# A change to a kernel

A Trainium2 kernel in Tile. Each change is traced through the code before it is run; then its result is given, and at the end why.

## The inputs

From the reference program:

~~~python
D_MODEL = 1024
BATCH = 1
SEQ = 256
DEPTH = 2
N_HEADS_MLA = 8
MLA_QK_NOPE = 64
MLA_QK_ROPE = 32
MLA_V = 64
MLA_Q_RANK = 768
MLA_KV_RANK = 256
MLA_QK = MLA_QK_NOPE + MLA_QK_ROPE
N_HEADS_SB = 8
SB_HEAD = 64
N_HEADS_MOBA = 8
MOBA_HEAD = 64
MOBA_BLOCK = 256
MOBA_TOPK = 3
MOBA_Q_CHUNK = 32
Q_BLOCK = 128
ROPE_THETA = 500000.0
PARTIAL_ROPE_DIM = MOBA_HEAD // 4
D_FF = 4 * D_MODEL
N_BRANCH = 3
EPS = 1e-6
NEG_INF = -1e30
W_MLA = N_HEADS_MLA * MLA_V
W_SB = N_HEADS_SB * SB_HEAD
W_MOBA = N_HEADS_MOBA * MOBA_HEAD
IN_SPLITS = (MLA_Q_RANK, MLA_KV_RANK, MLA_QK_ROPE, 3 * W_SB, 3 * W_MOBA, N_BRANCH * D_MODEL)
D_IN = sum(IN_SPLITS)
SPLIT_POINTS = [int(v) for v in np.cumsum(IN_SPLITS)[:-1]]
kernel_name = "hybrid_mla_stickbreak_moba_adaln"
_drawn_inputs = setup_inputs
def setup_inputs(seed: int = 0) -> dict:
    key = jax.random.key(seed)
    ks = jax.random.split(key, 24)
    f32 = jnp.float32
    def nrm(k, shape, fan_in):
        return jax.random.normal(k, shape, f32) * (fan_in ** -0.5)
    def gain(k, shape):
        return 1.0 + 0.02 * jax.random.normal(k, shape, f32)
    L = DEPTH
    return {
        "x": jax.random.normal(ks[0], (BATCH, SEQ, D_MODEL), f32),
        "c": jax.random.normal(ks[1], (BATCH, D_MODEL), f32),
        "positions": jnp.broadcast_to(jnp.arange(SEQ, dtype=jnp.int32)[None, :], (BATCH, SEQ)),
        "w_ada": nrm(ks[2], (L, D_MODEL, 6 * D_MODEL), D_MODEL),
        "b_ada": 0.02 * jax.random.normal(ks[3], (L, 6 * D_MODEL), f32),
        "norm1_g": gain(ks[4], (L, D_MODEL)),
        "norm2_g": gain(ks[5], (L, D_MODEL)),
        "w_in": nrm(ks[6], (L, D_MODEL, D_IN), D_MODEL),
        "q_norm_g": gain(ks[7], (L, MLA_Q_RANK)),
        "w_uq": nrm(ks[8], (L, MLA_Q_RANK, N_HEADS_MLA * MLA_QK), MLA_Q_RANK),
        "kv_norm_g": gain(ks[9], (L, MLA_KV_RANK)),
        "w_ukv": nrm(ks[10], (L, MLA_KV_RANK, N_HEADS_MLA * (MLA_QK_NOPE + MLA_V)), MLA_KV_RANK),
        "w_o_mla": nrm(ks[11], (L, W_MLA, D_MODEL), W_MLA),
        "w_o_sb": nrm(ks[12], (L, W_SB, D_MODEL), W_SB),
        "w_o_moba": nrm(ks[13], (L, W_MOBA, D_MODEL), W_MOBA),
        "w_out": nrm(ks[14], (L, D_MODEL, D_MODEL), D_MODEL),
        "w_ff1": nrm(ks[15], (L, D_MODEL, D_FF), D_MODEL),
        "w_ff2": nrm(ks[16], (L, D_FF, D_MODEL), D_FF),
        "final_norm_g": gain(ks[17], (D_MODEL,)),
    }
def setup_inputs(seed=0):
    import zlib
    import numpy as np
    out = dict(_drawn_inputs(seed))
    spreads = {}
    factors = {'norm1_g': 5.169, 'norm2_g': 2.8, 'q_norm_g': 8.0, 'kv_norm_g': 8.0, 'final_norm_g': 2.905}
    for name, (base, spread) in spreads.items():
        noise = np.random.default_rng([zlib.crc32(name.encode()), seed]).standard_normal(out[name].shape)
        drawn = base * np.exp(spread * noise) if base else spread * noise
        out[name] = __import__('jax').numpy.asarray(drawn.astype(out[name].dtype))
    for name, factor in factors.items():
        out[name] = (out[name] * factor).astype(out[name].dtype)
    return out
~~~

## The kernel

This version passes the check below.

~~~python
import math
from contextlib import ExitStack
import numpy as np
import concourse.bass as bass
import concourse.tile as tile
from concourse import mybir
from concourse._compat import with_exitstack
F32 = mybir.dt.float32
F32R = mybir.dt.float32r
BF = mybir.dt.bfloat16
I32 = mybir.dt.int32
AF = mybir.ActivationFunctionType
OP = mybir.AluOpType
AX = mybir.AxisListType
L = 2
D = 1024
S = 256
KT = D // 128
EPS = 1e-6
NEG = -1e30
TWO_PI = 2.0 * math.pi
PI_SAFE = 3.1415925
MAGIC = 12582912.0
C_ONE, C_INV, C_SEL = 0, 128, 130
C_E = 131
C_ID, C_RM, C_RB, C_U, C_MSM, C_MSB = 131, 259, 387, 515, 643, 771
C_W = 899
WS, WB, AHEAD = 3, 3, 2
ADA_V0, ADA_V1 = False, False
@with_exitstack
def trunk(ctx, tc, xT, cT, pos, consts, vecs, gfin, wada, win, wkpe, wuq, wukv, wo, wout, wff1, wff2, out):
    nc = tc.nc
    cpool = ctx.enter_context(tc.tile_pool(name="const", bufs=1))
    wpool = ctx.enter_context(tc.tile_pool(name="w", bufs=1))
    big = ctx.enter_context(tc.tile_pool(name="big", bufs=1))
    work = ctx.enter_context(tc.tile_pool(name="work", bufs=1))
    psum = ctx.enter_context(tc.tile_pool(name="psum", bufs=1, space=bass.MemoryType.PSUM))
    def mmps(name):
        return psum.tile([128, 2, 256], F32, name=name, tag="mm", bufs=3)
    def atps(name):
        return psum.tile([128, 2, 512], F32, name=name, tag="at", bufs=2)
    def msps(name):
        return psum.tile([128, 512], F32, name=name, tag="ms", bufs=1)
    def slot(name, dt=F32, shape=(128, 8, 256)):
        return big.tile(list(shape), dt, name=name, tag="slot", bufs=8)
    def t512(name, dt=F32):
        return work.tile([128, 2, 256], dt, name=name, tag="t512", bufs=4)
    def t768(name):
        return work.tile([128, 2, 384], F32, name=name, tag="t768", bufs=4)
    def t256(name):
        return work.tile([128, 256], F32, name=name, tag="t256", bufs=5)
    cst = cpool.tile([128, C_W], F32, name="cst")
    x = cpool.tile([128, KT, S], F32, name="x")
    ct = cpool.tile([128, KT], F32, name="ct")
    vec = cpool.tile([128, L, 72], F32, name="vec")
    gf = cpool.tile([128, KT], F32, name="gf")
    posi = work.tile([128, S], I32, name="posi", tag="t256", bufs=5)
    nc.sync.dma_start(ct, cT)
    nc.sync.dma_start(posi, bass.AP(tensor=pos.tensor, offset=pos.offset, ap=[[0, 128], [1, S]]))
    ident = cst[:, C_ID:C_ID + 128]
    rot_m = cst[:, C_RM:C_RM + 128]
    rot_b = cst[:, C_RB:C_RB + 128]
    upper = cst[:, C_U:C_U + 128]
    ones = cst[:, C_ONE:C_ONE + 128]
    msk = cpool.tile([128, 3, 128], BF, name="msk")
    ident_b, mask_sm, mask_sb = (msk[:, i, :] for i in range(3))
    neg_ones = cpool.tile([128, 128], F32, name="neg_ones")
    sel = cst[:, C_SEL:C_SEL + 1]
    def bc(ap):
        return ap[:, None, :].to_broadcast([128, 2, ap.shape[-1]])
    tab = cpool.tile([128, 4, S], F32, name="tab")
    cosm, cosb, sinm, sinb = (tab[:, i, :] for i in range(4))
    def table_angles():
        posf = t256("posf")
        nc.vector.tensor_copy(posf, posi)
        c1 = 6.28125
        c2 = np.array([TWO_PI - c1], np.float32).view(np.uint32)
        c2 = float((c2 & np.uint32(0xFFFFF000)).view(np.float32)[0])
        c3 = TWO_PI - c1 - c2
        ang = wpool.tile([128, 4, S], F32, name="ang", tag="wh", bufs=WB)
        n = wpool.tile([128, 4, S], F32, name="turns", tag="wl", bufs=WB)
        for i in range(4):
            nc.vector.tensor_scalar(ang[:, i, :], posf, cst[:, C_INV + i % 2:C_INV + i % 2 + 1], None, op0=OP.mult)
        nc.vector.tensor_scalar(n[:, 0:2, :], ang[:, 0:2, :], 1.0 / TWO_PI, 0.25, op0=OP.mult, op1=OP.add)
        nc.vector.tensor_scalar(n[:, 2:4, :], ang[:, 2:4, :], 1.0 / TWO_PI, None, op0=OP.mult)
        nc.vector.tensor_scalar(n, n, MAGIC, None, op0=OP.add)
        nc.vector.tensor_scalar(n, n, MAGIC, None, op0=OP.subtract)
        for c in (c1, c2, c3):
            nc.vector.scalar_tensor_tensor(ang, n, -c, ang, op0=OP.mult, op1=OP.add)
        nc.vector.tensor_scalar(ang[:, 0:2, :], ang[:, 0:2, :], math.pi / 2, None, op0=OP.add)
        nc.vector.tensor_scalar(ang, ang, PI_SAFE, -PI_SAFE, op0=OP.min, op1=OP.max)
        return ang
    joint = "natural_log_exp_and_others"
    tc.keep_in_program_order(nc.scalar.preload_act_table_set(joint))
    def sigmoid(dst, src, tmp):
        nc.scalar.activation(tmp, src, AF.Abs)
        nc.scalar.activation(tmp, tmp, AF.Exp, scale=-1.0)
        nc.scalar.activation(tmp, tmp, AF.Ln, bias=1.0)
        nc.vector.scalar_tensor_tensor(tmp, src, 0.0, tmp, op0=OP.min, op1=OP.subtract)
        nc.scalar.activation(dst, tmp, AF.Exp)
    csil = cpool.tile([128, KT], F32, name="csil")
    ctmp = cpool.tile([128, KT], F32, name="ctmp")
    sigmoid(csil, ct, ctmp)
    nc.vector.tensor_mul(csil, csil, ct)
    c32 = cpool.tile([128, KT, 32], F32, name="c32")
    nc.vector.tensor_copy(c32, csil[:, :, None].to_broadcast([128, KT, 32]))
    tc.no_sync_barrier()
    class Job:
        def __init__(self, src, f, parts, raw=False):
            self.src, self.f, self.parts, self.raw = src, f, parts, raw
    jobs = []
    side = []
    state = {"dma": 0, "split": 0}
    PIECES = 4
    def fetch(i):
        job = jobs[i]
        job.ws = wpool.tile([128, 2048], F32, name="ws", tag="ws", bufs=WS)
        o = 0
        for src in (job.src if isinstance(job.src, list) else [job.src]):
            n = src.shape[-1]
            nc.sync.dma_start(job.ws[:, o:o + n], src)
            o += n
            yield
    def fetch_to(i):
        while state["dma"] <= min(i, len(jobs) - 1):
            for _ in fetch(state["dma"]):
                pass
            state["dma"] += 1
    def split_piece():
        i, pc = divmod(state["split"], PIECES)
        if i >= len(jobs):
            return
        job = jobs[i]
        if job.raw:
            state["split"] += PIECES
            return
        if pc == 0:
            job.wh = wpool.tile([128, 2048], F32R, name="wh", tag="wh", bufs=WB)
            job.wl = wpool.tile([128, 2048], F32R, name="wl", tag="wl", bufs=WB)
        n = job.f // PIECES
        a = slice(pc * n, pc * n + n)
        nc.scalar.activation(job.wh[:, a], job.ws[:, a], AF.Copy)
        nc.vector.tensor_sub(job.wl[:, a], job.ws[:, a], job.wh[:, a].bitcast(F32))
        state["split"] += 1
    def split_to(i, pc):
        while state["split"] < min(PIECES * i + pc, PIECES * len(jobs)):
            split_piece()
    def pump():
        for g in list(side[:2]):
            if g[1] > 0:
                g[1] -= 1
                continue
            try:
                g[1] = next(g[0])
            except StopIteration:
                side.remove(g)
    def drain():
        while side:
            pump()
    def spawn(g):
        side.append([g, 0])
    def run(i):
        job = jobs[i]
        fetch_to(i + WS - 1)
        n = len(job.parts)
        split_to(i, PIECES)
        for j, part in enumerate(job.parts):
            split_to(i + AHEAD, PIECES * j // n + 1)
            part(*((job.ws,) if job.raw else (job.wh, job.wl)))
            split_to(i + AHEAD, PIECES * (j + 1) // n)
            pump()
    def split(dh, dl, src):
        nc.scalar.activation(dh, src, AF.Copy)
        nc.vector.tensor_sub(dl, src, dh.bitcast(F32))
    mods = [cpool.tile([128, 48], F32, name=f"mod{l}") for l in range(L)]
    ada_ws = {}
    def ada_fetch(l, chunk, halves=(0, 1)):
        for half in halves:
            t = slot("adaw")
            nc.sync.dma_start(t, wada[l, 2 * chunk + half].rearrange("p (k s) -> p k s", s=256))
            ada_ws[l, chunk, half] = t
    ada_ps = {}
    def ada_mm(l, chunk, alt=False):
        ps = mmps("adaps").rearrange("p a b -> p (a b)") if alt else msps("adaps")
        for half in range(2):
            ws = ada_ws.pop((l, chunk, half)).rearrange("p k s -> p (k s)")
            for i in range(4):
                nc.tensor.matmul(ps[32 * i:32 * i + 32, :], c32[:, 4 * half + i, :],
                                 ws[:, i * 512:(i + 1) * 512], start=half == 0, stop=half == 1,
                                 tile_position=(0, 32 * i))
        ada_ps[l, chunk] = ps
    def ada_acc(l, chunk):
        acc = work.tile([128, 512], F32, name="adaacc", tag="t512", bufs=4)
        nc.scalar.activation(acc, ada_ps[l, chunk], AF.Copy)
        ada_ps[l, chunk] = acc
    def ada_col(l, chunk, pick):
        acc = ada_ps[l, chunk]
        pc = mmps("adacol").rearrange("p a b -> p (a b)")
        for j in range(4):
            nc.tensor.matmul(pc[:, j:j + 1], acc[:, j * 128:(j + 1) * 128], pick, start=True, stop=True)
        ada_ps[l, chunk] = pc
    def ada_add(l, chunk):
        s = slice(4 * chunk, 4 * chunk + 4)
        nc.vector.tensor_add(mods[l][:, s], ada_ps.pop((l, chunk))[:, :4], vec[:, l, s])
    def ada_fin(l, chunk):
        ada_acc(l, chunk)
        ada_col(l, chunk, sel)
        ada_add(l, chunk)
    def ada_jobs(l, chunk, vec_engine):
        def part(half):
            def go(ws):
                if vec_engine:
                    if half == 0:
                        ada_ps[l, chunk] = work.tile([128, 512], F32, name="adav", tag="t512", bufs=4)
                    acc = ada_ps[l, chunk]
                    for i in range(4):
                        c = csil[:, 4 * half + i:4 * half + i + 1]
                        w = ws[:, i * 512:(i + 1) * 512]
                        if half == 0 and i == 0:
                            nc.vector.tensor_scalar(acc, w, c, None, op0=OP.mult)
                        else:
                            nc.vector.scalar_tensor_tensor(acc, w, c, acc, op0=OP.mult, op1=OP.add)
                else:
                    if half == 0:
                        ada_ps[l, chunk] = msps("adaps")
                    ps = ada_ps[l, chunk]
                    for i in range(4):
                        nc.tensor.matmul(ps[32 * i:32 * i + 32, :], c32[:, 4 * half + i, :],
                                         ws[:, i * 512:(i + 1) * 512], start=half == 0, stop=half == 1,
                                         tile_position=(0, 32 * i))
                if half == 1:
                    side.insert(0, [ada_fin_gen(l, chunk, vec_engine), 0])
            return go
        for half in range(2):
            pending.append(Job(wada[l, 2 * chunk + half], 2048, [part(half)], raw=True))
    pending = []
    every = {"n": 0, "k": 2}
    def add_job(job):
        jobs.append(job)
        every["n"] += 1
        if pending and every["n"] % every["k"] == 0:
            jobs.append(pending.pop(0))
    def flush():
        while pending:
            jobs.append(pending.pop(0))
    def ada_fin_gen(l, chunk, vec_engine):
        if not vec_engine:
            ada_acc(l, chunk)
        yield 0
        ada_col(l, chunk, ones[:, 0:1] if vec_engine else sel)
        ada_add(l, chunk)
    def col(l, sec, kt):
        return mods[l][:, sec * 8 + kt:sec * 8 + kt + 1]
    class Rms:
        def __init__(self, n, pairs):
            self.n, self.m, self.i = n, pairs, 0
        def square(self, a, b):
            sq = t512("sq")
            nc.scalar.activation(sq[:, 0, :], a, AF.Square)
            nc.scalar.activation(sq[:, 1, :], b, AF.Square)
            if self.i == 0:
                self.acc = work.tile([128, S], F32, name="sacc", tag="rr", bufs=2)
                nc.vector.tensor_add(self.acc, sq[:, 0, :], sq[:, 1, :])
            else:
                nc.vector.tensor_add(sq[:, 0, :], sq[:, 0, :], sq[:, 1, :])
                nc.vector.tensor_add(self.acc, self.acc, sq[:, 0, :])
            self.i += 1
        def sum(self):
            if self.i == self.m:
                self.ps = msps("ssum")
                nc.tensor.matmul(self.ps[:, :S], ones, self.acc, start=True, stop=True)
        def root(self):
            v = t256("v")
            nc.vector.tensor_scalar(v, self.ps[:, :S], 1.0 / self.n, EPS, op0=OP.mult, op1=OP.add)
            y = t256("y")
            nc.scalar.activation(y, v, AF.Ln)
            nc.scalar.activation(y, y, AF.Exp, scale=-0.5)
            nc.vector.tensor_mul(v, v, y)
            nc.vector.scalar_tensor_tensor(v, v, -0.5, y, op0=OP.mult, op1=OP.mult)
            r = work.tile([128, S], F32, name="rr", tag="rr", bufs=2)
            nc.vector.scalar_tensor_tensor(r, v, 1.5, y, op0=OP.add, op1=OP.mult)
            return r
    hh = cpool.tile([128, KT, S], F32R, name="hh")
    hl = cpool.tile([128, KT, S], F32R, name="hl")
    def x_pair(u):
        return x[:, 2 * u, :], x[:, 2 * u + 1, :]
    def gain(l, gofs, sc, ks=(0, KT), gs=None):
        if gs is None:
            gs = cpool.tile([128, KT], F32, name=f"gs{l}{sc}")
        a, b = ks
        nc.vector.scalar_tensor_tensor(gs[:, a:b], mods[l][:, sc * 8 + a:sc * 8 + b], 1.0,
                                       vec[:, l, gofs + a:gofs + b], op0=OP.add, op1=OP.mult)
        return gs
    def modulate(l, r, gs, sh, ks=range(KT)):
        ts = {}
        for k in list(ks) + [None]:
            if k is not None:
                ts[k] = t256("ht")
                nc.vector.scalar_tensor_tensor(ts[k], x[:, k, :], gs[:, k:k + 1], r, op0=OP.mult, op1=OP.mult)
                nc.scalar.activation(hh[:, k, :], ts[k], AF.Identity, bias=col(l, sh, k))
            if k is None or k > ks[0]:
                b = ks[-1] if k is None else k - 1
                nc.vector.scalar_tensor_tensor(hl[:, b, :], ts[b], col(l, sh, b), hh[:, b, :].bitcast(F32),
                                               op0=OP.add, op1=OP.subtract)
    def mm3(o, wh, wl, ah, al, first, last):
        nc.tensor.matmul(o, wh, ah, start=first, stop=False)
        nc.tensor.matmul(o, wh, al, start=False, stop=False)
        nc.tensor.matmul(o, wl, ah, start=False, stop=last)
    def half(ps, i, wh, wl, kts, ncol, c, ah, al):
        for k in range(kts):
            c0 = k * ncol + c
            mm3(ps[:, i, :], wh[:, c0:c0 + 128], wl[:, c0:c0 + 128], ah[:, k, :], al[:, k, :],
                k == 0, k == kts - 1)
    def job(src, f, kts, act, done, ncol=256, before=None, outer=False):
        cell = {}
        def part(j, i):
            def go(wh, wl):
                if i == 0:
                    if j == 0 and before:
                        before()
                    cell["ps"] = mmps("ps")
                ah, al = act()
                half(cell["ps"], i, wh, wl, kts, ncol, j * 256 + i * 128, ah, al)
                if i == 1:
                    done(cell["ps"], j)
            return go
        def both(wh, wl):
            ps = mmps("ps")
            ah, al = act()
            for k in range(kts):
                for i in range(2):
                    c = k * ncol + i * 128
                    for n, (w, a) in enumerate(((wh, ah), (wh, al), (wl, ah))):
                        nc.tensor.matmul(ps[:, i, :], w[:, c:c + 128], a[:, k, :],
                                         start=i == 0 and k == 0 and n == 0, stop=k == kts - 1 and n == 2,
                                         skip_group_check=True)
            done(ps, 0)
        if outer:
            add_job(Job(src, f, [both]))
            return
        add_job(Job(src, f, [part(j, i) for j in range(min(ncol, 512) // 256) for i in range(2)]))
    def v_job(src, cell, u, done=None):
        st = {}
        def part(t):
            def go(wh, wl):
                if t == 0:
                    if u == 0:
                        cell["v"] = work.tile([128, 2, 512], F32, name="v", tag="v", bufs=2)
                    st["ps"] = mmps("vps")
                ps = st["ps"]
                for k in range(KT):
                    s = slice(k * 256, k * 256 + 256)
                    mm3(ps[:, t, :], hh[:, k, t * 128:t * 128 + 128], hl[:, k, t * 128:t * 128 + 128],
                        wh[:, s], wl[:, s], k == 0, k == KT - 1)
                if t == 1:
                    nc.scalar.activation(cell["v"][:, :, u * 256:u * 256 + 256], ps, AF.Copy)
                    if done:
                        done()
            return go
        add_job(Job(src, 2048, [part(0), part(1)]))
    def v_part(ps, t, wh, wl, o, ks, first):
        for k in ks:
            s = slice(o, o + 256)
            o += 256
            for n, (a, w) in enumerate(((hh, wh), (hh, wl), (hl, wh))):
                nc.tensor.matmul(ps[:, t, :], a[:, k, t * 128:t * 128 + 128], w[:, s],
                                 start=first and t == 0 and k == ks[0] and n == 0,
                                 stop=not first and k == ks[-1] and n == 2, skip_group_check=True)
    def first_jobs(qk_done, sbv, start):
        banks = {}
        def bank(u):
            if u not in banks:
                if u < 4:
                    t = atps("first")
                    for n in range(2):
                        banks[u + n] = t[:, n, :].rearrange("p (a b) -> p a b", b=256)
                else:
                    banks[u] = mmps("first")
            return banks[u]
        def part(u, i, hi):
            def go(wh, wl):
                ps = bank(u)
                o = 1024 * (u % 2)
                ks = range(4 * hi, 4 * hi + 4)
                if u < 4:
                    for k in ks:
                        c = o + (k - 4 * hi) * 256 + i * 128
                        for n, (w, a) in enumerate(((wh, hh), (wh, hl), (wl, hh))):
                            nc.tensor.matmul(ps[:, i, :], w[:, c:c + 128], a[:, k, :],
                                             start=not hi and i == 0 and k == 0 and n == 0,
                                             stop=bool(hi) and k == KT - 1 and n == 2, skip_group_check=True)
                    if hi and i:
                        qk_done(u)(ps, 0)
                else:
                    v_part(ps, i, wh, wl, o, ks, not hi)
                    if hi and i:
                        if u == 4:
                            sbv["v"] = work.tile([128, 2, 512], F32, name="v", tag="v", bufs=2)
                        nc.scalar.activation(sbv["v"][:, :, (u - 4) * 256:(u - 3) * 256], ps, AF.Copy)
                        if u == 5:
                            start()
            return go
        for hi in range(2):
            for u in (0, 2, 4):
                jobs.append(Job([win[0, u + n][:, hi * 1024:hi * 1024 + 1024] for n in range(2)], 2048,
                                [part(u + n, i, hi) for n in range(2) for i in range(2)]))
    def av(pT, v, p, oh, ol):
        po = mmps("po")
        for h in range(2):
            d = slice(64 * h, 64 * h + 64)
            vc = slice(p * 128 + 64 * h, p * 128 + 64 * h + 64)
            nc.tensor.matmul(po[d, 0, :], v[:, 0, vc], pT[:, h, 0:256], start=True, stop=False,
                             tile_position=(0, 64 * h))
        for h in range(2):
            d = slice(64 * h, 64 * h + 64)
            vc = slice(p * 128 + 64 * h, p * 128 + 64 * h + 64)
            nc.tensor.matmul(po[d, 0, 128:256], v[:, 1, vc], pT[:, h, 256:384], start=False, stop=True,
                             tile_position=(0, 64 * h))
        split(oh[:, p, :], ol[:, p, :], po[:, 0, :])
    def masked(ps, cols, mask, stop):
        nc.tensor.matmul(ps[:, cols], ident_b, mask, start=False, stop=stop, skip_group_check=True)
    def sb_attn(qk, v, p, out):
        z = atps("z")
        for s in range(2):
            for h in range(2):
                d = slice(64 * h, 64 * h + 64)
                q, k = qk[d, 2 * p, :], qk[d, 2 * p + 1, :]
                if s == 0:
                    nc.tensor.matmul(z[:, h, 0:256], k[:, 0:128], q, start=True, stop=False, skip_group_check=True)
                else:
                    nc.tensor.matmul(z[:, h, 256:384], k[:, 128:256], q[:, 128:256], start=False, stop=False,
                                     skip_group_check=True)
        for h in range(2):
            for c in (0, 256):
                masked(z[:, h, :], slice(c, c + 128), mask_sb, True)
        l = t768("l")
        zv = z[:, :, 0:384]
        nc.scalar.activation(l, zv, AF.Abs)
        nc.scalar.activation(l, l, AF.Exp, scale=-1.0)
        nc.scalar.activation(l, l, AF.Ln, bias=1.0)
        nc.vector.scalar_tensor_tensor(l, zv, 0.0, l, op0=OP.max, op1=OP.add)
        yield 1
        for h in range(2):
            for o, w, c in ((0, upper, l[:, h, 0:256]), (128, neg_ones, l[:, h, 256:384]),
                            (256, upper, l[:, h, 256:384])):
                nc.tensor.matmul(z[:, h, o:o + c.shape[-1]], w, c, start=False, stop=True, skip_group_check=True)
        a = t768("a")
        nc.scalar.activation(a, zv, AF.Exp)
        yield 0
        av(a, v, p, *out)
    def sm_attn(qs, ks, v, p, o, scale):
        s = atps("s")
        for h in range(2):
            nc.tensor.matmul(s[:, h, 0:128], qs[h][:, 0:128], ks[h][:, 0:128], start=True, stop=False,
                             skip_group_check=True)
        for h in range(2):
            nc.tensor.matmul(s[:, h, 128:384], qs[h][:, 128:256], ks[h], start=False, stop=False,
                             skip_group_check=True)
        for h in range(2):
            for c in (0, 256):
                masked(s[:, h, :], slice(c, c + 128), mask_sm, True)
        st = work.tile([128, 12], F32, name="st", tag="st", bufs=4)
        nc.vector.tensor_reduce(st[:, 0:2], s[:, :, 0:128], axis=AX.X, op=OP.max)
        nc.vector.tensor_reduce(st[:, 2:4], s[:, :, 128:384], axis=AX.X, op=OP.max)
        nc.vector.tensor_scalar(st[:, 4:8], st[:, 0:4], -scale, None, op0=OP.mult)
        e = t768("e")
        for i, (a, b) in enumerate(((0, 128), (128, 384))):
            for h in range(2):
                c = 2 * i + h
                nc.scalar.activation(e[:, h, a:b], s[:, h, a:b], AF.Exp, scale=scale,
                                     bias=st[:, 4 + c:5 + c], accum_out=st[:, 8 + c:9 + c])
        yield 0
        nc.vector.reciprocal(st[:, 0:4], st[:, 8:12])
        for i, (a, b) in enumerate(((0, 128), (128, 384))):
            for h in range(2):
                c = 2 * i + h
                nc.vector.tensor_scalar(e[:, h, a:b], e[:, h, a:b], st[:, c:c + 1], None, op0=OP.mult)
        yield 0
        pt = atps("pt")
        for h in range(2):
            nc.tensor.transpose(pt[:, h, 0:128], e[:, h, 0:128], ident)
            nc.tensor.transpose(pt[:, h, 128:256], e[:, h, 128:256], ident)
            nc.tensor.transpose(pt[:, h, 256:384], e[:, h, 256:384], ident)
        pT = t768("pT")
        nc.scalar.activation(pT, pt[:, :, 0:384], AF.Copy)
        yield 0
        av(pT, v, p, *o)
    def otile(name):
        t = slot(name, F32R)
        return t[:, 0:4, :], t[:, 4:8, :]
    def hact():
        return hh, hl
    def rope(ps, dst, n, rot, co, si):
        raw = t512("raw")
        nc.scalar.activation(raw[:, :n, :], ps[:, :n, :], AF.Copy)
        yield 0
        rp = mmps("rp")
        nc.tensor.matmul(rp[:, :n, :], rot, raw[:, :n, :], start=True, stop=True)
        t2 = t512("t2")
        if n == 2:
            nc.vector.tensor_mul(t2, rp, bc(si))
            nc.vector.tensor_mul(raw, raw, bc(co))
        else:
            nc.vector.tensor_mul(t2[:, 0, :], rp[:, 0, :], si)
            nc.vector.tensor_mul(raw[:, 0, :], raw[:, 0, :], co)
        dst(raw, t2)
    def layer(l):
        T = {}
        mark = len(jobs)
        def sb_done(p):
            def done(ps, j):
                if p == 0:
                    T["sbqk"] = slot("sbqk")
                nc.scalar.activation(T["sbqk"][:, 2 * p, :], ps[:, 0, :], AF.Copy, scale=0.125)
                nc.vector.tensor_copy(T["sbqk"][:, 2 * p + 1, :], ps[:, 1, :])
            return done
        sbv, mbv = {}, {}
        def start_sb():
            T["osb"] = otile("osb")
            for p in range(4):
                spawn(sb_attn(T["sbqk"], sbv["v"], p, T["osb"]))
        if l == 0:
            first_jobs(sb_done, sbv, start_sb)
        else:
            for p in range(4):
                job(win[l, p], 2048, KT, hact, sb_done(p), outer=p == 0)
            v_job(win[l, 4], sbv, 0)
            v_job(win[l, 5], sbv, 1, start_sb)
        def mb_done(p):
            def done(ps, j):
                if p == 0:
                    T["mbqk"] = slot("mbqk")
                def fin(raw, t2):
                    nc.vector.tensor_add(T["mbqk"][:, 2 * p:2 * p + 2, :], raw, t2)
                side.insert(0, [rope(ps, fin, 2, rot_b, cosb, sinb), 0])
            return done
        if l == 0:
            for c in range(4, 10):
                ada_jobs(0, c, ADA_V0)
        else:
            for c in (8, 9):
                ada_jobs(1, c, ADA_V1)
        for p in range(4):
            job(win[l, 6 + p], 2048, KT, hact, mb_done(p))
        def start_mb():
            T["omb"] = otile("omb")
            for p in range(4):
                qs = [T["mbqk"][64 * h:64 * h + 64, 2 * p, :] for h in range(2)]
                ks = [T["mbqk"][64 * h:64 * h + 64, 2 * p + 1, :] for h in range(2)]
                spawn(sm_attn(qs, ks, mbv["v"], p, T["omb"], 0.125))
        v_job(win[l, 10], mbv, 0)
        v_job(win[l, 11], mbv, 1, start_mb)
        def lat_norm(k0, n, gofs):
            lat, lh, ll = T["lat"], T["lh"], T["ll"]
            q = Rms(n * 128, n // 2)
            for u in range(n // 2):
                q.square(lat[:, k0 + 2 * u, :], lat[:, k0 + 2 * u + 1, :])
                yield 0
                q.sum()
            r = q.root()
            yield 0
            for k in range(n):
                t = t256("lt")
                nc.vector.scalar_tensor_tensor(t, lat[:, k0 + k, :], vec[:, l, gofs + k:gofs + k + 1], r,
                                               op0=OP.mult, op1=OP.mult)
                split(lh[:, k0 + k, :], ll[:, k0 + k, :], t)
                if k % 2:
                    yield 0
        def lat_done(u):
            def done(ps, j):
                if u == 0:
                    T["lat"] = slot("lat")
                    T["lh"] = slot("lath", F32R)
                    T["ll"] = slot("latl", F32R)
                nc.scalar.activation(T["lat"][:, 2 * u:2 * u + 2, :], ps, AF.Copy)
                if u == 0:
                    side.insert(0, [lat_norm(0, 2, 70), 0])
                if u == 3:
                    side.insert(0, [lat_norm(2, 6, 64), 0])
            return done
        for u in range(4):
            job(win[l, 12 + u], 2048, KT, hact, lat_done(u))
        def gate_done(b, u):
            def done(ps, j):
                if u == 0:
                    T["g", b] = slot("gate")
                sigmoid(T["g", b][:, 2 * u:2 * u + 2, :], ps, t512("gtmp"))
            return done
        def gates(b):
            for u in range(4):
                job(win[l, 16 + 4 * b + u], 2048, KT, hact, gate_done(b, u))
        def oproj(b, key, mode):
            def done(u2):
                def d(ps, j):
                    if mode == 0 and u2 == 0 and j == 0:
                        T["m"] = slot("merged")
                    if mode == 2 and u2 == 0 and j == 0:
                        T["mh"], T["ml"] = slot("mh", F32R), slot("ml", F32R)
                    m, g = T["m"], T["g", b]
                    s = slice(4 * u2 + 2 * j, 4 * u2 + 2 * j + 2)
                    if mode == 0:
                        nc.vector.tensor_mul(m[:, s, :], g[:, s, :], ps)
                    else:
                        t = t512("otmp")
                        nc.vector.tensor_mul(t, g[:, s, :], ps)
                        nc.vector.tensor_add(m[:, s, :], m[:, s, :], t)
                    if mode == 2:
                        split(T["mh"][:, s, :], T["ml"][:, s, :], m[:, s, :])
                return d
            for u2 in range(2):
                job(wo[l, b, u2], 2048, 4, lambda: T[key], done(u2), ncol=512,
                    before=(drain if mode == 2 and u2 == 0 else None))
        cell = {}
        def kpe(wh, wl):
            T["km"] = slot("km")
            ps = mmps("kpe")
            half(ps, 0, wh, wl, KT, 128, 0, hh, hl)
            def fin(raw, t2):
                nc.vector.tensor_add(raw[:, 0, :], raw[:, 0, :], t2[:, 0, :])
                nc.vector.tensor_copy(T["km"][64:96, :, :], raw[64:96, 0:1, :].to_broadcast([32, 8, 256]))
            side.insert(0, [rope(ps, fin, 1, rot_m, cosm, sinm), 0])
        add_job(Job(wkpe[l], 1024, [kpe]))
        gates(1)
        nope_done = lambda key: lambda u: lambda ps, j: [
            nc.scalar.activation(T[key][0:64, 4 * (u + j) + 2 * i + h, :], ps[64 * h:64 * h + 64, i, :], AF.Copy)
            for i in range(2) for h in range(2)]
        kv = []
        def ukv(j, i):
            def go(wh, wl):
                if i == 0:
                    cell["kn"] = mmps("kn")
                half(cell["kn"], i, wh, wl, 2, 1024, j * 256 + i * 128, T["lh"], T["ll"])
                if i == 1:
                    nope_done("km")(0)(cell["kn"], j)
            return go
        def mla_v(t):
            def go(wh, wl):
                if t == 0:
                    cell["mv"] = work.tile([128, 2, 512], F32, name="mv", tag="v", bufs=2)
                ps = mmps("mvps")
                for k in range(2):
                    s = slice(k * 1024 + 512, k * 1024 + 1024)
                    mm3(ps, T["lh"][:, k, t * 128:t * 128 + 128], T["ll"][:, k, t * 128:t * 128 + 128],
                        wh[:, s], wl[:, s], k == 0, k == 1)
                nc.scalar.activation(cell["mv"][:, t, :], ps.rearrange("p a b -> p (a b)"), AF.Copy)
            return go
        add_job(Job(wukv[l], 2048, [ukv(0, 0), ukv(0, 1), ukv(1, 0), ukv(1, 1), mla_v(0), mla_v(1)]))
        def qlat():
            return T["lh"][:, 2:8, :], T["ll"][:, 2:8, :]
        def qpe_done(ps, j):
            T["qm"] = slot("qm")
            def fin(raw, t2):
                nc.vector.tensor_add(raw, raw, t2)
                for i in range(2):
                    for h in range(4):
                        nc.vector.tensor_copy(T["qm"][64:96, 4 * i + h, :], raw[32 * h:32 * h + 32, i, :])
            side.insert(0, [rope(ps, fin, 2, rot_m, cosm, sinm), 0])
        def start_mla():
            T["omla"] = otile("omla")
            for p in range(4):
                qs = [T["qm"][0:96, 2 * p + h, :] for h in range(2)]
                ks = [T["km"][0:96, 2 * p + h, :] for h in range(2)]
                spawn(sm_attn(qs, ks, cell["mv"], p, T["omla"], 1.0 / math.sqrt(96.0)))
        def qn_done(u):
            def done(ps, j):
                nope_done("qm")(u)(ps, j)
                if u == 1:
                    start_mla()
            return done
        job(wuq[l, 0], 1536, 6, qlat, qpe_done)
        for u in range(2):
            job(wuq[l, 1 + u], 1536, 6, qlat, qn_done(u))
        oproj(1, "osb", 0)
        gates(2)
        oproj(2, "omb", 1)
        gates(0)
        oproj(0, "omla", 2)
        rms = {}
        def x_update(u, ps, sec):
            for i in range(2):
                k = 2 * u + i
                nc.vector.scalar_tensor_tensor(x[:, k, :], ps[:, i, :], col(l, sec, k), x[:, k, :],
                                               op0=OP.mult, op1=OP.add)
            if u == 0:
                rms["q"] = Rms(D, 4)
            rms["q"].square(*x_pair(u))
        def x_done(u, ps, sec):
            if u == 3:
                rms["last"] = lambda: x_update(u, ps, sec)
            else:
                x_update(u, ps, sec)
        def wout_done(u):
            return lambda ps, j: x_done(u, ps, 2)
        def mact():
            return T["mh"], T["ml"]
        for u in range(4):
            job(wout[l, u], 2048, KT, mact, wout_done(u))
        fill1 = [(1, 0), (1, 1)] if l == 0 else [(1, 10), (1, 11)]
        fill2 = [(1, 4), (1, 5)] if l == 0 else []
        flush()
        def prefetch(fills, at):
            for n, (f, h) in enumerate((f, h) for f in fills for h in range(2)):
                hook(len(jobs) - at + n, (lambda f, h: lambda: ada_fetch(*f, halves=(h,)))(f, h))
        prefetch(fill1, 5)
        def seam(fs, then):
            def go():
                drain()
                tc.no_sync_barrier()
                with tc.manual_schedule():
                    gs = gain(l, 56, 4) if then == 2 else gain(l + 1, 48, 1) if then == 1 else None
                    for n, f in enumerate(fs):
                        ada_mm(*f, alt=n > 0)
                    rms["last"]()
                    rms["q"].sum()
                    if fs:
                        ada_acc(*fs[0])
                        ada_col(*fs[0], sel)
                    r = rms["q"].root()
                    for f in fs[1:]:
                        ada_acc(*f)
                        ada_col(*f, sel)
                    if then == 2:
                        modulate(l, r, gs, 3)
                    elif then == 1:
                        modulate(l + 1, r, gs, 0)
                    else:
                        for u in range(4):
                            o = t512("out")
                            for i in range(2):
                                k = 2 * u + i
                                nc.vector.scalar_tensor_tensor(o[:, i, :], x[:, k, :], gf[:, k:k + 1], r,
                                                               op0=OP.mult, op1=OP.mult)
                            nc.sync.dma_start(out[:, 2 * u:2 * u + 2, :], o)
                    for f in fs:
                        ada_add(*f)
                tc.no_sync_barrier()
            return go
        ff = {}
        def f1_done(g, u):
            def done(ps, j):
                if u == 0:
                    ff["h"], ff["l"] = slot("fh", F32R), slot("fl", F32R)
                r = t512("rl")
                nc.scalar.activation(r, ps, AF.Relu)
                s = slice(2 * u, 2 * u + 2)
                nc.scalar.activation(ff["h"][:, s, :], r, AF.Square)
                nc.vector.tensor_mul(r, r, r)
                nc.vector.tensor_sub(ff["l"][:, s, :], r, ff["h"][:, s, :].bitcast(F32))
            return done
        def f2(g, u, i):
            def go(wh, wl):
                if g == 0 and u == 0 and i == 0:
                    ff["acc"] = [atps(f"ff{n}") for n in range(2)]
                if u == 0 and i == 0:
                    ff["cur"] = ff["nh"], ff["nl"]
                fh, fl = ff["cur"]
                o = ff["acc"][u // 2][:, u % 2, i * 256:i * 256 + 256]
                for k in range(KT):
                    c0 = k * 256 + i * 128
                    st = g == 0 and k == 0 and i == 0
                    en = g == 3 and k == KT - 1
                    nc.tensor.matmul(o, wh[:, c0:c0 + 128], fh[:, k, :], start=st, stop=False, skip_group_check=True)
                    nc.tensor.matmul(o, wh[:, c0:c0 + 128], fl[:, k, :], start=False, stop=False,
                                     skip_group_check=True)
                    nc.tensor.matmul(o, wl[:, c0:c0 + 128], fh[:, k, :], start=False, stop=en, skip_group_check=True)
                if g == 3 and i == 1:
                    x_done(u, ff["acc"][u // 2][:, u % 2, :].rearrange("p (a b) -> p a b", b=256), 5)
            return go
        def ff1(g):
            for u in range(4):
                job(wff1[l, 4 * g + u], 2048, KT, hact, f1_done(g, u), outer=g == 0 and u == 0)
        def ff2(g):
            for u in range(4):
                add_job(Job(wff2[l, 4 * g + u], 2048, [f2(g, u, 0), f2(g, u, 1)]))
        hook(len(jobs), seam(fill1, 2))
        if l == 0:
            for l2, c in ((0, 10), (0, 11), (1, 2), (1, 3), (1, 6), (1, 7)):
                ada_jobs(l2, c, True)
        ff1(0)
        def latch():
            ff["nh"], ff["nl"] = ff["h"], ff["l"]
        hook(len(jobs), latch)
        ff1(1)
        ff2(0)
        hook(len(jobs), latch)
        ff1(2)
        ff2(1)
        hook(len(jobs), latch)
        ff1(3)
        ff2(2)
        hook(len(jobs), latch)
        prefetch(fill2, 4)
        ff2(3)
        flush()
        hook(len(jobs), seam(fill2, 1 if l + 1 < L else 0))
    hooks = {}
    def hook(i, f):
        hooks.setdefault(i, []).append(f)
    for l in range(L):
        layer(l)
    with tc.manual_schedule():
        nc.sync.dma_start(cst[:, :C_E], consts[:, :C_E])
        ada_fetch(0, 2)
        nc.sync.dma_start(vec, vecs)
        nc.sync.dma_start(x, xT)
        ada_fetch(0, 0)
        fetch_to(1)
        ada_fetch(0, 3)
        third = fetch(2)
        state["dma"] = 3
        next(third)
        ada_fetch(0, 1)
        next(third)
        fetch_to(3)
        nc.sync.dma_start(cst[:, C_E:], consts[:, C_E:])
        nc.sync.dma_start(gf, gfin)
        nc.gpsimd.memset(neg_ones, -1.0)
        for i, c in enumerate((C_ID, C_MSM, C_MSB)):
            nc.gpsimd.tensor_copy(msk[:, i, :], cst[:, c:c + 128])
        ang = table_angles()
        ada_mm(0, 2)
        ada_fin(0, 2)
        q = Rms(D, 4)
        for u in range(4):
            q.square(*x_pair(u))
        q.sum()
        r = q.root()
        ada_mm(0, 0)
        ada_fin(0, 0)
        gs0 = gain(0, 48, 1, (0, 4))
        split_to(0, PIECES // 2)
        modulate(0, r, gs0, 0, range(4))
        split_to(2, 0)
        nc.scalar.activation(tab, ang, AF.Sin)
        nc.scalar.preload_act_table_set(joint)
        for i in range(2):
            for part in jobs[i].parts:
                part(jobs[i].wh, jobs[i].wl)
        split_to(2, PIECES // 2)
        ada_mm(0, 3)
        for part in jobs[2].parts[:2]:
            part(jobs[2].wh, jobs[2].wl)
        ada_fin(0, 3)
        ada_mm(0, 1)
        ada_fin(0, 1)
        gain(0, 48, 1, (4, 8), gs0)
        split_to(2, PIECES)
        for part in jobs[2].parts[2:]:
            part(jobs[2].wh, jobs[2].wl)
        modulate(0, r, gs0, 0, range(4, 8))
    tc.no_sync_barrier()
    for i in range(3, len(jobs)):
        for f in hooks.get(i, []):
            f()
        run(i)
    for f in hooks.get(len(jobs), []):
        f()
def constants():
    f = np.float32
    c = np.zeros((128, C_W), f)
    p = np.arange(128)
    c[:, C_ID:C_ID + 128] = np.eye(128, dtype=f)
    for base, group, half in ((C_RM, 32, 16), (C_RB, 64, 8)):
        for g0 in range(0, 128, group):
            for i in range(half):
                c[g0 + half + i, base + g0 + i] = -1.0
                c[g0 + i, base + g0 + half + i] = 1.0
    c[:, C_U:C_U + 128] = np.where(p[:, None] >= p[None, :], -1.0, 0.0)
    c[:, C_ONE:C_ONE + 128] = 1.0
    q = p[:, None]
    k = p[None, :]
    c[:, C_MSM:C_MSM + 128] = np.where(k <= q, 0.0, NEG)
    c[:, C_MSB:C_MSB + 128] = np.where(q < k, 0.0, NEG)
    theta = f(500000.0)
    inv_m = theta ** (-np.arange(0, 32, 2, dtype=f) / f(32))
    inv_b = theta ** (-np.arange(0, 16, 2, dtype=f) / f(16))
    c[:, C_INV] = inv_m[p % 16]
    c[:, C_INV + 1] = np.where(p % 64 < 16, inv_b[p % 8], f(0))
    c[[0, 32, 64, 96], C_SEL] = 1.0
    return c
def pack(w, cols, kt=None):
    k, n = w.shape[-2:]
    w = w.reshape(w.shape[:-2] + (k // 128, 128, n // cols, cols))
    ax = list(range(w.ndim - 4))
    b = w.ndim - 4
    w = w.transpose(ax + [b + 2, b + 1, b, b + 3])
    return np.ascontiguousarray(w.reshape(w.shape[:-2] + (-1,)))
def columns(v):
    v = v.reshape(v.shape[:-1] + (-1, 128))
    return np.swapaxes(v, -1, -2)
def layout(i):
    a = {k: np.asarray(v) for k, v in i.items()}
    d = {}
    d["xT"] = np.ascontiguousarray(a["x"][0].T.reshape(KT, 128, S).transpose(1, 0, 2))
    d["cT"] = np.ascontiguousarray(columns(a["c"][0]))
    d["pos"] = np.ascontiguousarray(a["positions"])
    d["consts"] = constants()
    vec = np.concatenate([columns(a[n]) for n in ("b_ada", "norm1_g", "norm2_g", "q_norm_g", "kv_norm_g")], axis=-1)
    d["vecs"] = np.ascontiguousarray(vec.transpose(1, 0, 2))
    d["gfin"] = np.ascontiguousarray(columns(a["final_norm_g"]))
    w = pack(a["w_ada"], 512)
    d["wada"] = np.ascontiguousarray(
        w.reshape(L, 12, 128, 2, 2048).transpose(0, 1, 3, 2, 4).reshape(L, 24, 128, 2048))
    w = a["w_in"]
    ql, ckv, kpe, sb, mb, gt = np.split(w, [768, 1024, 1056, 2592, 4128], axis=-1)
    def heads(t):
        q, k, v = np.split(t, 3, axis=-1)
        qk = np.stack([q.reshape(L, D, 4, 128), k.reshape(L, D, 4, 128)], axis=3).reshape(L, D, 1024)
        return np.concatenate([qk, v], axis=-1)
    d["win"] = pack(np.concatenate([heads(sb), heads(mb), ckv, ql, gt], axis=-1), 256)
    d["wkpe"] = pack(np.concatenate([kpe] * 4, axis=-1), 128)[:, 0]
    uq = a["w_uq"].reshape(L, 768, 8, 96)
    d["wuq"] = pack(np.concatenate([uq[..., 64:].reshape(L, 768, 256), uq[..., :64].reshape(L, 768, 512)],
                                   axis=-1), 256)
    ukv = a["w_ukv"].reshape(L, 256, 8, 128)
    d["wukv"] = pack(np.concatenate([ukv[..., :64].reshape(L, 256, 512), ukv[..., 64:].reshape(L, 256, 512)],
                                    axis=-1), 1024)[:, 0]
    d["wo"] = pack(np.stack([a["w_o_mla"], a["w_o_sb"], a["w_o_moba"]], axis=1), 512)
    d["wout"] = pack(a["w_out"], 256)
    d["wff1"] = pack(a["w_ff1"], 256)
    w = a["w_ff2"].reshape(L, 4, 1024, 1024)
    d["wff2"] = np.ascontiguousarray(pack(w, 256).reshape(L, 16, 128, 2048))
    return d
NAMES = ["xT", "cT", "pos", "consts", "vecs", "gfin", "wada", "win", "wkpe", "wuq", "wukv", "wo", "wout",
         "wff1", "wff2"]
def kernel(**inputs):
    import concourse.bacc as bacc
    from concourse.bass_utils import run_bass_kernel_spmd
    d = layout(inputs)
    nc = bacc.Bacc("TRN2", target_bir_lowering=False, num_devices=1)
    args = [nc.dram_tensor(n, d[n].shape, mybir.dt.from_np(d[n].dtype), kind="ExternalInput").ap() for n in NAMES]
    o = nc.dram_tensor("outT", (128, KT, S), F32, kind="ExternalOutput").ap()
    with tile.TileContext(nc) as tc:
        trunk(tc, *args, o)
    r = run_bass_kernel_spmd(nc, [{n: d[n] for n in NAMES}], core_ids=[0])
    y = np.asarray(r.results[0]["outT"])
    return np.ascontiguousarray(y.transpose(1, 0, 2).reshape(D, S).T)[None]
~~~

## The check

Each version is built for the chip and then run in the instruction-level simulator with its race detector on. The run must end, and the outputs must be finite and agree with the reference within bounds. A version can fail by a data race, a semaphore race, a deadlock, NaN or inf, wrong values, a read of memory that it has not written, or a refusal by the build. The simulator fills memory that was never written with NaN and refuses most reads of bytes that still belong to an earlier tile. Tile gives a tile its slot at its first write; tiles of one tag take their slots in the order in which the code first writes them, while other ready work may be reordered; a deadlock over slots is found when the kernel is built. The race detector takes semaphore waits and drains, with what follows from them, as order. Queue order serves between TensorE's matmuls and transposes, except in the row-tile case below; on another engine it does not order a compute instruction's write after an earlier compute instruction's read, whatever the distance. It also counts as data races, when nothing orders them, two engines on one PSUM bank and 32-partition quadrant, reads included; two matmuls from different row tiles of one tiling mode into one bank and quadrant; and two Pool instructions in which different Q7 cores both read or both write the same 16 partitions, the cores being counted from each operand's start partition. A wait on an engine's compute instruction covers its earlier compute instructions. Most reads of SBUF or PSUM bytes last written under another tensor's name are refused, padding included.

## Change 1, to the kernel above

~~~diff
--- before.py
+++ after.py
@@ -26,6 +26,7 @@
 C_ID, C_RM, C_RB, C_U, C_MSM, C_MSB = 131, 259, 387, 515, 643, 771
 C_W = 899
 WS, WB, AHEAD = 3, 3, 2
+WARM = 14, 4, 2, 4, 3
 ADA_V0, ADA_V1 = False, False
 @with_exitstack
 def trunk(ctx, tc, xT, cT, pos, consts, vecs, gfin, wada, win, wkpe, wuq, wukv, wo, wout, wff1, wff2, out):
@@ -180,22 +181,23 @@
             nc.sync.dma_start(t, wada[l, 2 * chunk + half].rearrange("p (k s) -> p k s", s=256))
             ada_ws[l, chunk, half] = t
     ada_ps = {}
-    def ada_mm(l, chunk, alt=False):
-        ps = mmps("adaps").rearrange("p a b -> p (a b)") if alt else msps("adaps")
-        for half in range(2):
+    def ada_mm(l, chunk, alt=False, halves=(0, 1)):
+        if 0 in halves:
+            ada_ps[l, chunk] = mmps("adaps").rearrange("p a b -> p (a b)") if alt else msps("adaps")
+        ps = ada_ps[l, chunk]
+        for half in halves:
             ws = ada_ws.pop((l, chunk, half)).rearrange("p k s -> p (k s)")
             for i in range(4):
                 nc.tensor.matmul(ps[32 * i:32 * i + 32, :], c32[:, 4 * half + i, :],
                                  ws[:, i * 512:(i + 1) * 512], start=half == 0, stop=half == 1,
                                  tile_position=(0, 32 * i))
-        ada_ps[l, chunk] = ps
     def ada_acc(l, chunk):
         acc = work.tile([128, 512], F32, name="adaacc", tag="t512", bufs=4)
         nc.scalar.activation(acc, ada_ps[l, chunk], AF.Copy)
         ada_ps[l, chunk] = acc
-    def ada_col(l, chunk, pick):
+    def ada_col(l, chunk, pick, own=False):
         acc = ada_ps[l, chunk]
-        pc = mmps("adacol").rearrange("p a b -> p (a b)")
+        pc = msps("adacol") if own else mmps("adacol").rearrange("p a b -> p (a b)")
         for j in range(4):
             nc.tensor.matmul(pc[:, j:j + 1], acc[:, j * 128:(j + 1) * 128], pick, start=True, stop=True)
         ada_ps[l, chunk] = pc
@@ -400,10 +402,19 @@
                         if u == 5:
                             start()
             return go
+        def across(wh, wl):
+            for k in range(4):
+                for u in range(2):
+                    for i in range(2):
+                        c = 1024 * u + k * 256 + i * 128
+                        for n, (w, a) in enumerate(((wh, hh), (wh, hl), (wl, hh))):
+                            nc.tensor.matmul(bank(u)[:, i, :], w[:, c:c + 128], a[:, k, :],
+                                             start=i == 0 and k == 0 and n == 0, stop=False, skip_group_check=True)
         for hi in range(2):
             for u in (0, 2, 4):
                 jobs.append(Job([win[0, u + n][:, hi * 1024:hi * 1024 + 1024] for n in range(2)], 2048,
                                 [part(u + n, i, hi) for n in range(2) for i in range(2)]))
+        jobs[0].parts.append(across)
     def av(pT, v, p, oh, ol):
         po = mmps("po")
         for h in range(2):
@@ -799,6 +810,8 @@
     for l in range(L):
         layer(l)
     with tc.manual_schedule():
+        wsrc = wpool.tile([128, 512], BF, name="wsrc", tag="wl", bufs=WB)
+        nc.gpsimd.memset(wsrc, 0.0)
         nc.sync.dma_start(cst[:, :C_E], consts[:, :C_E])
         ada_fetch(0, 2)
         nc.sync.dma_start(vec, vecs)
@@ -817,35 +830,53 @@
         nc.gpsimd.memset(neg_ones, -1.0)
         for i, c in enumerate((C_ID, C_MSM, C_MSB)):
             nc.gpsimd.tensor_copy(msk[:, i, :], cst[:, c:c + 128])
+        wps = mmps("warm").rearrange("p a b -> p (a b)")
+        def warm(n):
+            for _ in range(n):
+                nc.tensor.matmul(wps, wsrc[:, :128], wsrc, start=True, stop=True)
         ang = table_angles()
-        ada_mm(0, 2)
-        ada_fin(0, 2)
+        warm(WARM[0])
+        ada_mm(0, 2, halves=(0,))
+        warm(WARM[1])
+        ada_mm(0, 2, halves=(1,))
+        ada_acc(0, 2)
+        ada_col(0, 2, sel)
+        warm(WARM[2])
         q = Rms(D, 4)
         for u in range(4):
             q.square(*x_pair(u))
+        ada_add(0, 2)
+        ada_mm(0, 0, alt=True, halves=(0,))
+        warm(WARM[3])
         q.sum()
+        warm(WARM[4])
         r = q.root()
-        ada_mm(0, 0)
-        ada_fin(0, 0)
+        ada_mm(0, 0, halves=(1,))
+        ada_acc(0, 0)
+        ada_col(0, 0, sel, own=True)
+        ada_add(0, 0)
         gs0 = gain(0, 48, 1, (0, 4))
-        split_to(0, PIECES // 2)
+        split_to(0, PIECES)
         modulate(0, r, gs0, 0, range(4))
         split_to(2, 0)
         nc.scalar.activation(tab, ang, AF.Sin)
         nc.scalar.preload_act_table_set(joint)
-        for i in range(2):
-            for part in jobs[i].parts:
-                part(jobs[i].wh, jobs[i].wl)
-        split_to(2, PIECES // 2)
+        jobs[0].parts[4](jobs[0].wh, jobs[0].wl)
+        for part in jobs[1].parts[:4]:
+            part(jobs[1].wh, jobs[1].wl)
+        split_to(2, PIECES)
         ada_mm(0, 3)
+        ada_mm(0, 1, alt=True)
+        ada_acc(0, 3)
+        ada_acc(0, 1)
         for part in jobs[2].parts[:2]:
             part(jobs[2].wh, jobs[2].wl)
-        ada_fin(0, 3)
-        ada_mm(0, 1)
-        ada_fin(0, 1)
+        ada_col(0, 3, sel)
+        ada_add(0, 3)
+        ada_col(0, 1, sel)
+        ada_add(0, 1)
         gain(0, 48, 1, (4, 8), gs0)
-        split_to(2, PIECES)
-        for part in jobs[2].parts[2:]:
+        for part in jobs[2].parts[2:4]:
             part(jobs[2].wh, jobs[2].wl)
         modulate(0, r, gs0, 0, range(4, 8))
     tc.no_sync_barrier()
~~~

### Trace

1. The hunks in order.
   - `WARM = 14, 4, 2, 4, 3`: five repeat counts.
   - `ada_mm` gains `halves`. The PSUM tile is made only when 0 is in `halves`, and is kept in `ada_ps`.
   - `ada_col` gains `own`, which selects tag "ms" (1 bank) instead of "mm" (3 banks).
   - `across` is a fifth part on `jobs[0]`, writing the "at" banks of u=0 and u=1.
   - `wsrc` is [128,512] BF in tag "wl", with a Pool memset.
   - `wps` is one "mm" bank, and `warm` issues bf16 matmuls into it.
   - The prologue is reordered: ada chunks 2, 0, 3, 1, then squares, root, splits and first jobs.

2. PSUM total. "mm" is 3 banks, "at" is 2×2 and "ms" is 1, so 8 of 8. No tag or count grows. `wps` is 512 fp32, which is exactly one bank.

3. Does "mm" run out, now that `wps` holds a slot from `warm(14)` to `warm(WARM[4])`? First writes in code order:
   - warm takes A, adacol(0,2) takes B, adaps(0,0) takes C. All three are live until `ada_add(0,2)` frees B.
   - adaps(0,1) needs a slot. B, whose last read was `ada_add(0,2)`, and A, whose last write was warm(3), are both past in code.
   - "first" u=4 takes the other of these and stays live.
   - adacol(0,3) takes C, free since `ada_acc(0,0)`.
   - adacol(0,1) takes the slot of adaps(0,1), released by `ada_acc(0,1)`, which is coded before the u=4 parts.
   - "first" u=5 needs one more, and both `ada_add` calls precede it.

   Every release is coded before the write that needs it, so no slot cycle forms here.

4. "ms" has one slot. Order: adaps(0,2), ssum, adacol(0,0), adaps(0,3). The last accesses are `ada_acc(0,2)`, the first line of `root`, `ada_add(0,0)` and `ada_acc(0,3)`. `q.sum()` follows `ada_acc(0,2)`. `own=True` follows `r = q.root()`, so ssum has been read. adaps(0,0) was moved to "mm" by `alt=True`; in "ms" it would have held the bank open across `q.sum()`. Each occupant ends before the next starts.

5. Does a split accumulation survive the warm matmuls? Half 0 has `start=half == 0` on each of four column tiles, outputs at partitions 32i. The Trainium skill says a first matmul clears bits only over its own bank and the quadrants it writes. `warm` writes another bank, and so do `q.sum` (ms) and the half 0 of chunk 0 (C). Half 1 therefore adds to half 0. Its `ps = ada_ps[l, chunk]` finds the same tile, because `ada_acc(0,0)` replaces the entry only after half 1. Seam calls use the default `(0, 1)` and still create the tile.

6. Row tiles: `ada_mm` contracts 128 partitions with `tile_position=(0, 32 * i)`, and `warm` uses the full 128 rows. No two row tiles meet in a bank, and queue order suffices among these TensorE writes.

7. `across`, with k, u, i, n by hand.
   - k=0,u=0,i=0,n=0: `start` is true in bank 0 and clears its bits. u=0,i=1 has start false; columns 256–511 have clear bits, so it overwrites. u=1 does the same in its own bank.
   - k=2,u=1,i=1: c = 1024+512+128 = 1664, inside 2048.
   - k=3,u=1,i=1: c = 1920, and 1920+128 = 2048, the exact end.

   The formula equals `o + (k - 4*hi)*256 + i*128` of the old part. `bank(0)` fills entries 0 and 1, so `bank(1)` makes no second tile. Job 3 then uses `start=not hi...`, false, and adds.

8. Are part indices right? `jobs[0].parts` has 4 entries plus `across`, so index 4 is `across`; the four old parts are not called, so nothing is summed twice. `jobs[1].parts[:4]` is complete, and `jobs[2].parts[2:4]` is u=5. `run` begins at 3, so the length 5 never enters the pacing.

9. Tag "wl": wsrc, turns, wl0 fill 3 slots. wl1 is the fourth, written in `split_to(2, 0)`, after the last `warm`; by then turns, dead after `table_angles`, has freed its slot, and the warms need only `wsrc` and `wps`. wl2 reuses a freed slot such as that of wsrc. "wh": ang, wh0, wh1, then wh2 needs ang, last read by `AF.Sin`, coded before `split_to(2, PIECES)`. No engine waits on work queued behind itself. `wsrc` takes 1 KiB in an 8 KiB slot, so SBUF does not grow.

10. Unwritten reads: `nc.gpsimd.memset(wsrc, 0.0)` covers all 512 columns of 128 partitions, and Pool writes SBUF, which is legal. Operands `wsrc[:, :128]` and `wsrc` give a [128,512] output. `wps` is never read, so its zeros reach no result.

11. Order of values.
    - `gain(..., (0, 4))` reads mods columns 8–11, chunk 2, added before `q.sum`.
    - `modulate` on k 0–3 reads columns 0–3, chunk 0, added just before.
    - Chunks 3 and 1 (columns 12–15 and 4–7) are added before the second gain and modulate.
    - `hh` and `hl` k 0–3 exist before `across`; the final None trip writes `hl` for k=3.
    - `sel` is column 130, inside the first const DMA, and `vec` is loaded by its own DMA.

12. "t512" has 4 slots: adaacc(0,2) and three sq fill it. The fourth sq needs a freed slot: that of adaacc(0,2), read by `ada_col(0, 2, sel)`, coded earlier and dependent on that copy and on `sel`, or that of the first sq.

13. DMA side: `fetch_to(3)` needs ws0, released by the splits of job 0. Those depend on no later DMA of that queue: the ident part of cst feeds only msk and rot. `split_to(0, PIECES)` merely brings the release earlier.

14. Engine conflicts on one bank: chunk 0's adacol in "ms" is written by TensorE after the Vector read of ssum, a tracked slot release. "first" u=4 likewise follows `ada_add(0,2)` or the last warm. Neither leaves two engines in one bank.

15. Weighing: no fault follows from the printed lines. The riskiest new access is the half-1 accumulation of chunk 0 across `q.sum` and the warms; it is closed by `alt=True`, which places it in its own bank. The remaining doubt is slot handling under `manual_schedule`, where the order counted in step 3 closes. The forecast is a pass.

Verdict before the run: it passes the check (chance of passing: 90 in 100).

### Result

The version passed the check.

## Why change 1 passed

A near version deadlocked:

~~~text
DeadlockException: Deadlock detected!
Tile ws_127 (needed by I-128, InstDMACopy from kernel.py::122) is waiting for a slot of tag 'ws' (without tag= or offset=, a tile's tag is its name) of pool 'w' (bufs=3); all of that tag's slots are held by ws_110, ws_113, ws_120.
If the tiles on a line above must be live at the same time, raise bufs= for their tag or give some of them another tag.
  line 964, in kernel: with tile.TileContext(nc) as tc:
~~~

From that version to this one:

~~~diff
--- before.py
+++ after.py
@@ -811,4 +811,6 @@
         layer(l)
     with tc.manual_schedule():
+        wsrc = wpool.tile([128, 512], BF, name="wsrc", tag="wl", bufs=WB)
+        nc.gpsimd.memset(wsrc, 0.0)
         nc.sync.dma_start(cst[:, :C_E], consts[:, :C_E])
         ada_fetch(0, 2)
@@ -829,6 +831,4 @@
         for i, c in enumerate((C_ID, C_MSM, C_MSB)):
             nc.gpsimd.tensor_copy(msk[:, i, :], cst[:, c:c + 128])
-        wsrc = wpool.tile([128, 512], BF, name="wsrc", tag="wl", bufs=WB)
-        nc.gpsimd.memset(wsrc, 0.0)
         wps = mmps("warm").rearrange("p a b -> p (a b)")
         def warm(n):
~~~

The weak point is Pool queue order in the prologue. `fetch_to(3)` wants a fourth "ws" tile where `WS` is 3. `nc.sync.dma_start(cst[:, C_E:], consts[:, C_E:])` is issued behind it on the sync queue, and the three `msk` copies on Pool read those constants.

A "ws" slot frees only when `split_to(0, PIECES)` has run. In code that stands after `ada_acc(0, 2)` and `q.root()`, which wait on TensorE work issued behind `warm(WARM[0])`. Every warm matmul reads `wsrc`.

Here `nc.gpsimd.memset(wsrc, 0.0)` is the first Pool instruction of the block, so the warms need nothing from the later constants.

In the near version the memset followed the `msk` copies. That closes a ring: `ws_127`, the constants DMA, the `msk` copies, the memset, the warms, the split, `ws_127`. The message names the slot end, with `ws_110`, `ws_113` and `ws_120` as holders, likely jobs 0 to 2. It does not name the Pool leg, but only `wsrc` and its memset moved.

The deciding rule is printed in no message; the code and the outcomes of the two versions support it: inside `manual_schedule` the written order of each queue holds, so a memset behind a blocked copy is blocked too.

On a chip. No chip run of this version is shown, and a pass in the simulator leaves that open.

The trace in hindsight. Step 13 came nearest: it asked whether the splits of job 0 depend on a later sync DMA, but never named the Pool memset's place, which makes the answer no. Step 10 quoted that memset for coverage and for Pool's right to write SBUF, not for its place.

Step 13, "the ident part of cst feeds only msk and rot", is false: those columns also hold `ident`, read by transposes in `sm_attn`, and `upper`, read in `sb_attn`; neither runs in the prologue. Step 3, "All three are live until", is false: `ada_add(0, 2)` is written before `ada_mm(0, 0, alt=True, halves=(0,))`, so in code order B's last read precedes C's first write. Step 1, "ada chunks 2, 0, 3, 1, then squares, root, splits and first jobs", is false as an order: the squares and `q.root()` stand between chunk 2 and the second half of chunk 0, and the splits of jobs 0 and 1, `across` and the parts of `jobs[1]` stand before chunks 3 and 1.

The pass settles step 15's doubt about slots under `manual_schedule`.

To carry over. When a fixed-order prologue gains an instruction that early TensorE work must wait for, check what stands ahead of it on its own queue, and whether any of that waits on a DMA queued behind a slot which the TensorE work itself must free.
